# A change to a kernel

A Trainium2 kernel in raw Bass for eight cores. Each change is traced through the code before it is run; then its result is given, and at the end why.

## The inputs

From the reference program:

~~~python
D_MODEL = 1024
BATCH = 8
SEQ = 2048
DEPTH = 1
HEAD_DIM = 64
N_HEADS_A = 8
N_KV_A = 2
N_HEADS_B = 8
N_KV_B = 2
WIDTH_A = N_HEADS_A * HEAD_DIM
WIDTH_B = N_HEADS_B * HEAD_DIM
MIX_WIDTH = WIDTH_A + WIDTH_B
KV_A = N_KV_A * HEAD_DIM
KV_B = N_KV_B * HEAD_DIM
SPLIT_SIZES = (WIDTH_A, KV_A, KV_A, WIDTH_A, WIDTH_B, KV_B, KV_B, WIDTH_B)
IN_COLS = sum(SPLIT_SIZES)
Q_BLOCK = 128
WINDOW = 128
GRID_W = 64
ROPE_THETA = 10000.0
N_BUCKETS = 32
MAX_DISTANCE = 128
EPS = 1e-6
MASK_VALUE = -1e30
def setup_inputs(seed: int = 0) -> dict:
    key = jax.random.key(seed)
    ks = jax.random.split(key, 14)
    f32 = jnp.float32
    x = jax.random.normal(ks[0], (BATCH, SEQ, D_MODEL), f32)
    c = jax.random.normal(ks[1], (BATCH, D_MODEL), f32)
    w_ada = jax.random.normal(ks[2], (DEPTH, D_MODEL, 3 * D_MODEL), f32) * (0.3 * D_MODEL ** -0.5)
    b_ada = jax.random.normal(ks[3], (DEPTH, 3 * D_MODEL), f32) * 0.01
    g_pre = 1.0 + 0.05 * jax.random.normal(ks[4], (DEPTH, D_MODEL), f32)
    g_post = 1.0 + 0.05 * jax.random.normal(ks[5], (DEPTH, D_MODEL), f32)
    w_in = jax.random.normal(ks[6], (DEPTH, D_MODEL, IN_COLS), f32) * D_MODEL ** -0.5
    qn_a = 1.0 + 0.05 * jax.random.normal(ks[7], (DEPTH, HEAD_DIM), f32)
    kn_a = 1.0 + 0.05 * jax.random.normal(ks[8], (DEPTH, HEAD_DIM), f32)
    sink_b = jax.random.normal(ks[9], (DEPTH, N_HEADS_B), f32)
    w_out = jax.random.normal(ks[10], (DEPTH, MIX_WIDTH, D_MODEL), f32) * MIX_WIDTH ** -0.5
    rel_table = jax.random.normal(ks[11], (N_BUCKETS, N_HEADS_B), f32) * 0.5
    return {"x": x, "c": c, "w_ada": w_ada, "b_ada": b_ada, "g_pre": g_pre,
            "g_post": g_post, "w_in": w_in, "qn_a": qn_a, "kn_a": kn_a,
            "sink_b": sink_b, "w_out": w_out, "rel_table": rel_table}
~~~

## The kernel

This version passes the check below. Parts that the changes do not touch are left out, as marked.

~~~python
import contextlib
import numpy as np
import concourse.bass as bass
import concourse.mybir as mybir
from concourse.bass_utils import run_bass_kernel_spmd
F32 = mybir.dt.float32
BF16 = mybir.dt.bfloat16
AF = mybir.ActivationFunctionType
ALU = mybir.AluOpType
AX = mybir.AxisListType
S = 2048
D = 1024
NT = 16
KC = 8
EPS = 1e-6
N_CORES = 8
def _t5_bucket(rel):
    nb = 16
    max_exact = 8
    ret = (rel > 0).astype(np.int32) * nb
    n = np.abs(rel)
    nf = np.maximum(n, max_exact).astype(np.float32)
    large = max_exact + (np.log(nf / np.float32(max_exact)) / np.float32(np.log(128 / max_exact)) * np.float32(nb - max_exact)).astype(np.int32)
    large = np.minimum(large, nb - 1)
    return ret + np.where(n < max_exact, n, large)
def _constants():
    freqs = (10000.0 ** (-np.arange(0, 32, 2, dtype=np.float32) / 32)).astype(np.float32)
# ... lines 28 to 34 left out
    rope = np.tile(np.concatenate([cos_a, cos_b, sin_a, sin_b], axis=1), (4, 1)).astype(np.float32)
# ... lines 36 to 44 left out
    cbf = np.concatenate([np.eye(128, dtype=np.float32), sel_q, sel_k], axis=1)
    return dict(rope=np.ascontiguousarray(rope), onehot=onehot, madd8=madd8, cbf=np.ascontiguousarray(cbf))
def build_program():
    nc = bass.Bass("TRN2", target_bir_lowering=False)
    def din(name, shape):
        return nc.dram_tensor(name, list(shape), F32, kind="ExternalInput").ap()
# ... lines 51 to 69 left out
    out_d = nc.dram_tensor("out", [S, D], F32, kind="ExternalOutput").ap()
    row_t = nc.dram_tensor("row", [8, 512], F32, kind="Internal")
    scr_t = nc.dram_tensor("scr", [8, 128, 512], F32, kind="Internal")
    scr_d = scr_t.ap()
    bscr = nc.dram_tensor("bscr", [2, 128, 4, 3, 128], BF16, kind="Internal").ap()
# ... lines 75 to 79 left out
    with contextlib.ExitStack() as stack:
        TOTAL_WORDS = 52880
        big = stack.enter_context(nc.sbuf_tensor("big", [128, TOTAL_WORDS], F32))
        psum = stack.enter_context(nc.psum_tensor("psum", [128, 8, 512], F32))
        def sem(name):
            return stack.enter_context(nc.semaphore(name))
        off = [0]
        def region(words):
            o = off[0]
            off[0] += words
            return o
        o_hT = region(8192)
        o_G = region(8192)
        o_W = region(6144)
        o_QKA = region(5120)
        o_QB = region(4096)
        o_KB = region(1024)
# ... lines 97 to 100 left out
        o_A = region(4096)
        o_B = region(7680)
        o_SM = region(1024)
        assert off[0] <= TOTAL_WORDS
        def f32v(o, n, parts=slice(0, 128)):
            return big[parts, o:o + n]
        def bf16v(o, nwords, parts=slice(0, 128)):
            return big[parts, o:o + nwords].bitcast(BF16)
        hT = bf16v(o_hT, 8192).rearrange("p (k t) -> p k t", k=8)
        GT = bf16v(o_G, 8192).rearrange("p (k t) -> p k t", k=8)
        QKA = bf16v(o_QKA, 5120).rearrange("p (k t) -> p k t", k=5)
        QB = bf16v(o_QB, 4096).rearrange("p (k t) -> p k t", k=4)
        KB = bf16v(o_KB, 1024)
        V66 = bf16v(o_V, 2112).rearrange("p (s d) -> p s d", s=64)
        BT = f32v(o_BT, 3072).rearrange("p (h j) -> p h j", h=8)
        GG = f32v(o_GG, 1024)
# ... lines 117 to 121 left out
        SLOT_KB, SLOT_QB, SLOT_GB = 7, (8, 9, 10, 11), (0, 1, 2, 3)
        SLOT_GA = (4, 5, 6, 4)
        SLOT_WO = (11, 7, 8, 9, 10, 0, 1, 2)
        sm = [o_SM]
        def small(words):
            o = sm[0]
            sm[0] += words
            return o
        cbf = bf16v(small(192), 192)
        ident_bf, sel_q, sel_k = cbf[:, 0:128], cbf[:, 128:256], cbf[:, 256:384]
# ... lines 132 to 152 left out
        assert sm[0] <= o_SM + 1024
        wa32 = [f32v(o, 4096).rearrange("p (k n) -> p k n", k=8) for o in (o_G, o_G + 4096, o_hT, o_hT + 4096)]
        wk32 = f32v(o_G + 5120, 1024).rearrange("p (k n) -> p k n", k=8)
        wq32 = [f32v(o, 2048).rearrange("p (k n) -> p k n", k=8) for o in (o_G + 6144, o_G)]
        wv32 = f32v(o_G + 2048, 2048).rearrange("p (k n) -> p k n", k=8)
        wab = [bf16v(o_B + 3584 + i * 2048, 2048).rearrange("p (k n) -> p k n", k=8) for i in range(2)]
        xt = [f32v(o_QB + i * 1024, 1024) for i in range(7)] + [f32v(o_BT + 1544, 1024)]
        NXT = len(xt)
        cosT = f32v(o_A, 2048)
        sinT = f32v(o_A + 2048, 2048)
        xn = [bf16v(o_B + i * 512, 512) for i in range(4)] + [bf16v(o_G + 3072 + i * 512, 512) for i in range(4)]
        junk = bf16v(o_B + 2048, 512)
        sq = [bf16v(o_B + 2560 + i * 512, 512).rearrange("p (s t) -> p s t", s=2) for i in range(2)]
        rq = [f32v(o_B + 3584 + i * 512, 512) for i in range(2)]
        stage = [bf16v(o, 512).rearrange("p (s t) -> p s t", s=2) for o in (o_B + 4608, o_B + 5120, o_G + 2048, o_G + 2560)]
        o_t = (o_B + 5632, o_G)
        t1 = [f32v(o, 1024).rearrange("p (s t) -> p s t", s=2) for o in o_t]
        t2 = [f32v(o + 1024, 1024).rearrange("p (s t) -> p s t", s=2) for o in o_t]
        rel33 = big[0:32, o_BT:o_BT + 8]
        oh = big[0:32, o_BT + 8:o_BT + 520]
        frow = big[0:8, o_BT + 520:o_BT + 1032]
        madd = big[0:8, o_BT + 1032:o_BT + 1544]
        PT = [bf16v(o_A + i * 512, 512).rearrange("p (u q) -> p u q", u=2) for i in range(4)]
        On = f32v(o_A + 2048, 512)
        ident_f = f32v(o_A + 2560, 128)
        etmp = [f32v(o_A + 3072 + i * 512, 512) for i in range(2)]
        xg = [f32v(o_X + i * 512, 512) for i in range(2)]
        s4 = [f32v(o_B + i * 1536, 1536).rearrange("p (h j) -> p h j", h=4) for i in range(2)]
        P4 = [bf16v(o_B + 3072 + i * 768, 768).rearrange("p (h j) -> p h j", h=4) for i in range(2)]
        PTB = bf16v(o_B + 4608, 1536).rearrange("p (i c x) -> p i c x", i=8, c=3)
        T4 = [bf16v(o_B + 6144 + i * 768, 768).rearrange("p (s c x) -> p s c x", s=4, c=3) for i in range(2)]
        NXR = 6
        ytile = [f32v(o_QKA + i * 1024, 1024) for i in range(3)]
        hT_f = f32v(o_hT, 8192).rearrange("p (k w) -> p k w", k=8)
        xr = [hT_f[:, 4 * (i % 2):4 * (i % 2) + 4, 256 * (i // 2):256 * (i // 2) + 256] for i in range(NXR)]
        junk5 = PT[0]
        def bank(b, parts=slice(0, 128)):
            return psum[parts, b, :]
        def bank_bf(b):
            return psum[:, b, :].bitcast(BF16)
        def t_bank(nt, f):
            return (0, 1, 4, 5)[f] if nt == 0 else f % 2
        lo, hi = slice(0, 64), slice(64, 128)
        d_c, d_bada, d_gpre, d_gains, d_rope = sem("d_c"), sem("d_bada"), sem("d_gpre"), sem("d_gains"), sem("d_rope")
        d_rel, d_oh, d_madd, d_sink, d_cbf = sem("d_rel"), sem("d_oh"), sem("d_madd"), sem("d_sink"), sem("d_cbf")
        d_row, d_scr, d_bt, d_bgate, d_gpost = sem("d_row"), sem("d_scr"), sem("d_bt"), sem("d_bgate"), sem("d_gpost")
        d_wada = [sem(f"d_wada{i}") for i in range(4)]
        d_wgate = [sem(f"d_wgate{i}") for i in range(2)]
        d_xt = [sem(f"d_xt{i}") for i in range(NXT)]
        d_x2 = [sem(f"d_x2{i}") for i in range(NXT)]
        d_wk, d_wv = sem("d_wk"), sem("d_wv")
        d_wq = [sem(f"d_wq{i}") for i in range(2)]
        d_slot = [sem(f"d_slot{i}") for i in range(12)]
        d_wo = [sem(f"d_wo{i}") for i in range(8)]
        d_shuf = [sem(f"d_shuf{i}") for i in range(12)]
        d_bw = [sem(f"d_bw{i}") for i in range(2)]
        d_br = [sem(f"d_br{i}") for i in range(2)]
# ... lines 210 to 221 left out
        s_bqk, s_ttr, s_bts, s_bex, s_bes = sem("s_bqk"), sem("s_ttr"), sem("s_bts"), sem("s_bex"), sem("s_bes")
        s_bden, s_br, s_bn, s_bpv, s_bo = sem("s_bden"), sem("s_br"), sem("s_bn"), sem("s_bpv"), sem("s_bo")
        s_btr = sem("s_btr")
        s_y, s_ysq, s_yln, s_yrstd, s_yt, s_yadd = sem("s_y"), sem("s_ysq"), sem("s_yln"), sem("s_yrstd"), sem("s_yt"), sem("s_yadd")
        def rope_banks(r):
            return (2, 3) if r % 2 == 0 else (4, 5)
        def n_rt(r):
            return 11 * (r // 3) + (0, 3, 7)[r % 3]
        pre_jobs = [("kb", 0, 0), ("qb", 0, 0), ("qb", 1, 0), ("qb", 2, 0), ("qb", 3, 0), ("kb", 0, 1), ("kb", 0, 2), ("kb", 0, 3)]
        NP = len(pre_jobs)
        itersA = [(hp, qc, kb) for hp in range(4) for qc in range(4) for kb in range(NT)]
        nA = len(itersA)
        def a_banks(i):
            return (0, 1) if i % 2 == 0 else (2, 3)
        OB = (4, 5)
        def out_bank(tb):
            return (0, 2, 4)[tb % 3]
        nM = nA // 2
        others = [("gb", 3, 0)]
        for nt in range(1, 4):
            others += [("qb", j, nt) for j in range(4)] + [("gb", j, nt) for j in range(4)]
        work = [[] for _ in range(nM)]
        feats = []
        def place(m, job):
            feats.append(job)
            work[m].append(job + (0,))
            work[m + 1].append(job + (1,))
        for k, job in enumerate((("gb", 0, 0), ("gb", 1, 0), ("ga", 0, 0), ("gb", 2, 0))):
            place(2 * k, job)
        for G in range(1, 16):
            m0 = 8 * G
            if G >= 2:
                work[m0].append(("bpv", G - 2, 0, 0))
            work[m0 + 1].append(("atr", G - 1, 0, 0))
            if 2 * (G - 1) < len(others):
                place(m0 + 2, others[2 * (G - 1)])
            place(m0 + 4, ("ga", G // 4, G % 4))
            if 2 * (G - 1) + 1 < len(others):
                place(m0 + 6, others[2 * (G - 1) + 1])
            if G in (13, 14):
                work[m0 + 6].append(("g1", G - 13, 0, 0))
                work[m0 + 10].append(("g2", G - 13, 0, 0))
        number = {job: k for k, job in enumerate(feats)}
        gates = [job for job in feats if job[0] in ("ga", "gb")]
        gate_number = {job: k for k, job in enumerate(gates)}
        in_bank6 = [w[0:3] for ws in work for w in ws if w[3] == 0] + [("bpv", NT - 2, 0), ("atr", 15, 0), ("bpv", NT - 1, 0)]
        order6 = {job: k for k, job in enumerate(in_bank6)}
        def keys(n):
            return (1 if n == 0 else 0), (2 if n == NT - 1 else 3)
        def sp_program(e):
            for cb in range(4):
                e.dma_start(out=wa32[cb], in_=wada_v[cb]).then_inc(d_wada[cb], 16)
                for tb in ((0, 1), (2, 3), (), ())[cb]:
                    e.dma_start(out=xt[tb], in_=x_v[tb]).then_inc(d_xt[tb], 16)
            e.wait_ge(s_wc, 2)
            e.dma_start(out=wk32, in_=wk_d.rearrange("p (k n) -> p k n", k=8)).then_inc(d_wk, 16)
            for i in range(2):
                e.dma_start(out=wq32[i], in_=wq_d[i].rearrange("p (k n) -> p k n", k=8)).then_inc(d_wq[i], 16)
            for tb in range(4, 8):
                e.dma_start(out=xt[tb], in_=x_v[tb]).then_inc(d_xt[tb], 16)
            e.dma_start(out=wv32, in_=wv_d.rearrange("p (k n) -> p k n", k=8)).then_inc(d_wv, 16)
            e.wait_ge(s_xn, 4)
            for tb in range(8, 12):
                e.dma_start(out=xt[tb - 8], in_=x_v[tb]).then_inc(d_x2[tb - 8], 16)
            e.wait_ge(s_frow, 1)
            e.dma_start(out=row_t.ap(), in_=frow).then_inc(d_row, 16)
            for r in range(12):
                sp_shuffle(e, r, r // 3)
            e.dma_start(out=GG[0:1, :], in_=gpost_d).then_inc(d_gpost, 16)
            for n in range(NT):
                for hb in range(2):
                    sp_b_move(e, n, hb)
                if n == 10:
                    e.wait_ge(s_fev, number[("ga", 2, 3)] + 1)
                    e.dma_start(out=grow, in_=bgate_d).then_inc(d_bgate, 16)
                if 11 <= n < 14:
                    e.wait_ge(s_f, number[("ga", 3, n - 11)] + 1)
                    for tb in range(2 * (n - 11), 2 * (n - 11) + 2):
                        sp_xr(e, tb)
            for tb in range(NT - 1):
                e.wait_ge(s_yadd, tb + 1)
                e.dma_start(out=out_v[tb], in_=ytile[tb % 3]).then_inc(d_out[tb % 3], 16)
                if tb + NXR < NT:
                    sp_xr(e, tb + NXR)
            for u in range(2):
                e.wait_ge(s_yadd, NT + u)
                e.dma_start(out=out_v[NT - 1][:, u * 512:(u + 1) * 512], in_=ytile[(NT - 1) % 3][:, u * 512:(u + 1) * 512]).then_inc(d_out[(NT - 1) % 3], 16)
            for i in range(3):
                e.wait_ge(d_out[i], 16 * (len(range(i, NT, 3)) + (1 if i == (NT - 1) % 3 else 0)))
        def sp_b_move(e, n, hb):
            c0, c1 = keys(n)
            e.wait_ge(s_btr, 4 * n + 2 * hb + 2)
            if n >= 1:
                e.wait_ge(d_br[hb], 64 * n)
            e.dma_start(out=bscr[hb, :, :, c0:c1, :], in_=T4[hb][:, :, c0:c1, :]).then_inc(d_bw[hb], 16)
            e.wait_ge(d_bw[hb], 16 * (n + 1))
            if n >= 1:
                e.wait_ge(s_bpv, n)
            for s in range(4):
                e.dma_start(out=PTB[32 * s:32 * s + 32, 4 * hb:4 * hb + 4, c0:c1, :],
                            in_=bscr[hb, :, s, c0:c1, :].rearrange("(i a) c x -> a i c x", i=4)).then_inc(d_br[hb], 16)
        def sp_xr(e, tb):
            e.dma_start(out=xr[tb % NXR], in_=x_v[tb].rearrange("p (k w) -> p k w", k=4)).then_inc(d_xr[tb % NXR], 16)
        def sp_shuffle(e, r, nt):
            tsl = slice(nt * 512, (nt + 1) * 512)
            st = stage[r % 4]
            e.wait_ge(s_rst, r + 1)
            for q in range(4):
                if r % 3 == 0:
                    d0 = 64 * (q % 2) + 32 * (q // 2)
                    e.dma_start(out=QKA[d0:d0 + 32, 4, tsl], in_=st[32 * q:32 * q + 32, 0, :]).then_inc(d_shuf[r], 16)
                else:
                    for s in range(2):
                        d0 = 64 * (q // 2) + 32 * s
                        e.dma_start(out=QKA[d0:d0 + 32, 2 * (r % 3 - 1) + q % 2, tsl], in_=st[32 * q:32 * q + 32, s, :]).then_inc(d_shuf[r], 16)
        def pool_program(e):
            e.dma_start(out=cbf, in_=cbf_d).then_inc(d_cbf, 16)
            e.wait_ge(d_rope, 16)
            for tab, a0 in ((cosT, 0), (sinT, 96)):
                e.tensor_tensor(out=tab.rearrange("p (r c) -> p r c", r=32), in0=ropec[:, a0:a0 + 32].unsqueeze(2).broadcast_to([128, 32, 64]),
                                in1=ropec[:, a0 + 32:a0 + 96].unsqueeze(1).broadcast_to([128, 32, 64]), op=ALU.mult).then_inc(s_rtab, 1)
            e.wait_ge(d_wq[1], 16)
            e.tensor_copy(out=Wqkv[:, :, 384:640], in_=wq32[1]).then_inc(s_wq1, 1)
            pool_rope(e, 0)
            pool_rope(e, 1)
            e.wait_ge(s_xn, 8)
            for tb in range(12, 16):
# ... lines 349 to 369 left out
            for i in range(4):
                e.dma_start(out=wslot[SLOT_GB[i]], in_=wcol_v[9 + i]).then_inc(d_slot[SLOT_GB[i]], 16)
                if i < 3:
                    e.dma_start(out=wslot[SLOT_GA[i]], in_=wcol_v[5 + i]).then_inc(d_slot[SLOT_GA[i]], 16)
            for n in range(NT):
                for hb in range(2):
                    pool_b_norm(e, n, hb)
# ... lines 377 to 386 left out
                    if (n, hb) == (12, 1):
                        e.wait_ge(s_f, number[("gb", 1, 3)] + 1)
                        pool_wgate(e, 1, (0, 1))
                    if (n, hb) == (13, 0):
                        e.wait_ge(s_f, number[("gb", 3, 3)] + 1)
                        pool_wgate(e, 1, (2, 3))
                    if (n, hb) == (13, 1):
# ... lines 394 to 400 left out
                if n == 4:
                    e.wait_ge(s_f, number[("ga", 0, 3)] + 1)
                    e.dma_start(out=wslot[SLOT_GA[3]], in_=wcol_v[8]).then_inc(d_slot[SLOT_GA[3]], 16)
        def pool_wgate(e, n, pieces):
            for p in pieces:
                e.dma_start(out=wgate[n][:, 2 * p:2 * p + 2, :], in_=wada_v[4 + n][:, 2 * p:2 * p + 2, :]).then_inc(d_wgate[n], 16)
        def pool_wo(e, chunks):
            for ch in chunks:
                e.dma_start(out=woslot[SLOT_WO[ch]], in_=wout_v[:, ch, :]).then_inc(d_wo[ch], 16)
        def pool_xn(e, nt, tiles, r):
            e.wait_ge(s_radd, 2 * r + 2)
            e.wait_ge(s_rstd, nt + 1)
            e.wait_ge(s_T, 4 * (nt - 1))
            for i in tiles:
                tb = 4 * nt + i
                e.tensor_scalar(out=xn[4 * (nt % 2) + i], in0=xt[tb % NXT], scalar1=rstd1[:, tb:tb + 1], scalar2=1.0, op0=ALU.mult, op1=ALU.mult).then_inc(s_xn, 1)
        def pool_rope(e, r):
            a, b = t1[r % 2], t2[r % 2]
            e.wait_ge(s_rt, n_rt(r + 1))
            if r >= 1 and r % 3 < 2:
                e.wait_ge(s_radd, 2 * r)
            if r % 3 == 0:
                e.tensor_tensor(out=a[lo, 0, :], in0=a[lo, 0, :], in1=b[lo, 0, :], op=ALU.subtract).then_inc(s_radd, 1)
                e.wait_ge(s_radd, 2 * r + 1)
                e.tensor_tensor(out=a[hi, 0, :], in0=a[hi, 0, :], in1=b[hi, 0, :], op=ALU.add).then_inc(s_radd, 1)
            else:
                e.tensor_tensor(out=a[:, 0, :], in0=a[:, 0, :], in1=b[:, 0, :], op=ALU.subtract).then_inc(s_radd, 1)
                e.tensor_tensor(out=a[:, 1, :], in0=a[:, 1, :], in1=b[:, 1, :], op=ALU.add).then_inc(s_radd, 1)
        def pool_b_norm(e, n, hb):
            c0, c1 = keys(n)
            jsl = slice(128 * c0, 128 * c1)
            i0 = 8 * n + 4 * hb
            e.wait_ge(s_br, 2 * n + hb + 1)
            if n >= 1:
                e.wait_ge(s_btr, 4 * n + 2 * hb - 2)
            e.tensor_tensor(out=P4[hb][:, :, jsl], in0=s4[hb][:, :, jsl], in1=den[:, i0:i0 + 4].unsqueeze(2).broadcast_to([128, 4, 128 * (c1 - c0)]),
                            op=ALU.mult).then_inc(s_bn, 1)
        def pe_program(e):
# ... lines 439 to 443 left out
            for cb in range(4):
# ... lines 445 to 449 left out
                for j in range(4):
                    fc = cb * 4 + j
                    for kc in range(KC):
                        mm = e.matmul(bank(7)[:, fc:fc + 1], wab[cb % 2][:, kc, j * 128:(j + 1) * 128], cact_bf[:, kc:kc + 1],
                                      start=(kc == 0), stop=(kc == KC - 1))
                mm.then_inc(s_mod, 1)
            e.wait_ge(s_frow, 1)
            for nt in range(4):
# ... lines 458 to 475 left out
                pe_rope_sum(e, r + 2)
            for i in range(1, len(pre_jobs)):
                pe_pre(e, i)
            pe_a_qk(e, 0)
            pe_a_qk(e, 1)
            for m in range(nM):
# ... lines 482 to 486 left out
                pe_a_pv(e, 2 * m + 1)
                for k, a, b, part in work[m]:
                    if k == "bpv":
                        pe_b_pv(e, a)
                    elif k == "atr":
                        pe_a_tr(e, a)
                    elif k == "g1":
                        pe_gate(e, a)
                    elif k == "g2":
# ... lines 496 to 500 left out
            for tb in range(NT):
                pe_out(e, tb)
                if tb == 0:
                    pe_b_pv(e, NT - 2)
                if tb == 1:
                    pe_a_tr(e, 15)
                if tb == 8:
                    pe_b_pv(e, NT - 1)
        def pe_transpose(e, nt, fills):
            for f in fills:
                tps = bank_bf(t_bank(nt, f)).rearrange("p (k t) -> p k t", k=2)
                if nt >= 1:
                    e.wait_ge(s_hT, 2 * (4 * nt + f - 1))
                for i in range(4):
                    e.wait_ge(s_xn, 4 * nt + i + 1)
                    for k in range(2):
                        kc = 2 * f + k
                        mm = e.transpose(tps[:, k, i * 128:(i + 1) * 128], xn[4 * (nt % 2) + i][:, kc * 128:(kc + 1) * 128], ident_bf)
                mm.then_inc(s_T, 1)
        def pe_rope_proj(e, r, nt):
            ba, bb = rope_banks(r)
# ... lines 522 to 529 left out
            if r % 3 == 0:
                cols = ((ba, 0),)
            else:
                c0 = 128 + 256 * (r % 3 - 1)
                cols = ((ba, c0), (bb, c0 + 128))
            for b, c0 in cols:
                for kc in range(KC):
                    if r % 3 == 0:
                        e.wait_ge(s_hT, 8 * nt + kc + 1)
                    mm = e.matmul(bank(b), Wqkv[:, kc, c0:c0 + 128], hT[:, kc, tsl], start=(kc == 0), stop=(kc == KC - 1))
            mm.then_inc(s_rmm, 1)
        def pe_rope_sum(e, r):
            e.wait_ge(s_rsq, r + 1)
            if r >= 1:
                e.wait_ge(s_rln, r)
            if r % 3 == 0:
                e.matmul(bank(6), sel_k, sq[r % 2][:, 0, :], start=True, stop=True).then_inc(s_rss, 1)
            else:
                e.matmul(bank(6), sel_q, sq[r % 2][:, 0, :], start=True, stop=False)
                e.matmul(bank(6), sel_q, sq[r % 2][:, 1, :], start=False, stop=True).then_inc(s_rss, 1)
        def pe_v(e, i):
            if i == 0:
                e.wait_ge(s_wv, 1)
                e.wait_ge(s_a1, 1)
            if i >= 1:
                e.wait_ge(s_vev, i)
            for half in range(2):
                tb = 2 * i + half
                for kc in range(KC):
                    mm = e.matmul(bank(7)[:, half * 256:(half + 1) * 256], hT[:, kc, tb * 128:(tb + 1) * 128], Wqkv[:, kc, 640:896],
                                  start=(kc == 0), stop=(kc == KC - 1))
            mm.then_inc(s_v, 1)
        def pe_pre(e, i):
            k, j, nt = pre_jobs[i]
            slot = SLOT_KB if k == "kb" else SLOT_QB[j]
            if nt == 0:
                e.wait_ge(d_slot[slot], 16)
            if i < 2:
                e.wait_ge(s_hT, 32)
            if i >= 2:
                e.wait_ge(s_pfe, i - 1)
            for kc in range(KC):
                mm = e.matmul(bank(i % 2), wslot[slot][:, kc, :], hT[:, kc, nt * 512:(nt + 1) * 512], start=(kc == 0), stop=(kc == KC - 1))
            mm.then_inc(s_pf, 1)
        def pe_a_qk(e, i):
            hp, qc, kb = itersA[i]
            sL, sU = a_banks(i)
            if hp == 0 and qc == 0 and kb % 4 == 0:
                e.wait_ge(d_shuf[3 * (kb // 4)], 64)
            if hp % 2 == 0 and kb == 0:
                e.wait_ge(d_shuf[3 * qc + 1 + hp // 2], 128)
            if i == 0:
# ... lines 582 to 590 left out
        def pe_a_pv(e, i):
            hp, qc, kb = itersA[i]
            g = i // NT
            pt = PT[i % 4]
            if i == 0:
# ... lines 596 to 598 left out
            for u in range(2):
                if kb == 0 and g >= 1:
                    e.wait_ge(s_apc, 2 * g - 1 + u)
                for t in range(4):
                    mm = e.matmul(bank(OB[u])[:, 66 * t:66 * t + 65], pt[:, u, 128 * t:128 * t + 128], V66[:, 4 * kb + u, 0:65],
                                  start=(kb == 0 and t == 0), stop=(kb == NT - 1 and t == 3))
            mm.then_inc(s_pv, 1)
        def pe_a_tr(e, g):
            pe_wait_bank6(e, ("atr", g, 0))
            if g == 0:
                e.wait_ge(s_init, 7)
            e.wait_ge(s_apc, 2 * g + 2)
            for t in range(4):
                mm = e.transpose(bank(6)[:, 128 * t:128 * t + 128], On[:, 128 * t:128 * t + 128], ident_f)
            mm.then_inc(s_atr, 1)
        def pe_wait_bank6(e, job):
            k = order6[job]
            if k == 0:
                e.wait_ge(s_rln, 12)
                return
            kind, a, b = in_bank6[k - 1]
            if kind == "bpv":
                e.wait_ge(s_bo, 2 * a + 2)
            elif kind == "atr":
                e.wait_ge(s_ap, a + 1)
            elif kind == "g1":
                e.wait_ge(s_gr, 2 * a + 1)
            elif kind == "g2":
                e.wait_ge(s_gg, a + 1)
            else:
                e.wait_ge(s_fev, number[(kind, a, b)] + 1)
        def pe_feat(e, k, j, nt, part):
            if k == "qb":
                slot = SLOT_QB[j]
            elif k == "gb":
                slot = SLOT_GB[j]
                if nt == 0 and part == 0:
                    e.wait_ge(d_slot[slot], 16)
            else:
                slot = SLOT_GA[j]
                if nt == 0 and part == 0:
                    e.wait_ge(d_slot[slot], 32 if j == 3 else 16)
            if part == 0:
                pe_wait_bank6(e, (k, j, nt))
            for kc in range(4 * part, 4 * part + 4):
                mm = e.matmul(bank(6), wslot[slot][:, kc, :], hT[:, kc, nt * 512:(nt + 1) * 512], start=(kc == 0), stop=(kc == KC - 1))
            if part == 1:
                mm.then_inc(s_f, 1)
        def pe_gate(e, n):
            e.wait_ge(d_wgate[n], 64)
            pe_wait_bank6(e, ("g1", n, 0))
            for kc in range(KC):
                mm = e.matmul(bank(6, slice(0, 1)), cact_bf[:, kc:kc + 1], wgate[n][:, kc, :], start=(kc == 0), stop=(kc == KC - 1))
            mm.then_inc(s_g1, 1)
        def pe_gate_bcast(e, n):
            pe_wait_bank6(e, ("g2", n, 0))
            e.wait_ge(s_gr, 2 * n + 2)
            e.matmul(bank(6), ones_f[0:1, :], grow[:, n * 512:(n + 1) * 512], start=True, stop=True).then_inc(s_g2, 1)
        def pe_b_qk(e, n, h):
            j, parts = 2 * (h // 4) + h % 2, (lo, hi)[(h // 2) % 2]
            c0, c1 = keys(n)
            ksl = slice(128 * (n - 1 + c0), 128 * (n - 1 + c1))
            qsl = slice(128 * n, 128 * (n + 1))
            if n == 0 and h == 0:
                e.wait_ge(s_pfe, NP)
                e.wait_ge(s_vev, 8)
            else:
                e.wait_ge(s_ttr, 8 * n + h)
            if h == 0 and n % 4 == 0 and n >= 4:
                e.wait_ge(s_fev, number[("qb", 3, n // 4)] + 1)
            e.matmul(bank(7)[:, 0:128 * (c1 - c0)], QB[parts, j, qsl], KB[parts, ksl], start=True, stop=True).then_inc(s_bqk, 1)
        def pe_b_pv(e, n):
            c0, c1 = keys(n)
            pe_wait_bank6(e, ("bpv", n, 0))
            for hb in range(2):
                e.wait_ge(d_br[hb], 64 * (n + 1))
            for c in range(c0, c1):
                for u, parts in ((0, lo), (1, hi)):
                    mm = e.matmul(bank(6, parts).rearrange("p (i x) -> p i x", i=8), V66[:, 4 * (n - 1 + c) + 2 + u, 0:64], PTB[:, :, c, 64 * u:64 * u + 64],
                                  start=(c == c0), stop=(c == c1 - 1))
            mm.then_inc(s_bpv, 1)
        def pe_out(e, tb):
            b0 = out_bank(tb)
            if tb % 4 == 0:
                e.wait_ge(s_ap, 13 + tb // 4)
            e.wait_ge(s_bo, 2 * tb + 2)
            if tb < 2:
                e.wait_ge(s_exp, nA - 1 + tb)
            if tb == 2:
                e.wait_ge(s_apc, 2 * 16)
            if tb >= 3:
                e.wait_ge(s_yt, tb - 2)
            for n in range(2):
                for ch in range(8):
                    mm = e.matmul(bank(b0 + n), GT[:, ch, tb * 128:(tb + 1) * 128], woslot[SLOT_WO[ch]][:, n * 512:(n + 1) * 512],
                                  start=(ch == 0), stop=(ch == 7))
            mm.then_inc(s_y, 1)
        def act_program(e):
            e.dma_start(out=c_sb, in_=cT_d).then_inc(d_c, 16)
            e.dma_start(out=badaT, in_=badaT_d).then_inc(d_bada, 16)
            e.dma_start(out=gpreT, in_=gpreT_d).then_inc(d_gpre, 16)
            e.dma_start(out=ropec, in_=rope_d).then_inc(d_rope, 16)
            e.dma_start(out=gains, in_=gains_d).then_inc(d_gains, 16)
            e.dma_start(out=rel33, in_=rel_d).then_inc(d_rel, 16)
            e.dma_start(out=oh, in_=onehot_d).then_inc(d_oh, 16)
            e.dma_start(out=madd, in_=madd8_d).then_inc(d_madd, 16)
# ... lines 705 to 724 left out
            for nt in range(1, 4):
# ... lines 726 to 735 left out
                act_rope_rq(e, r + 2)
            for i in range(len(pre_jobs)):
                act_pre(e, i)
            for m in range(nM + 2):
# ... lines 740 to 742 left out
                if 1 <= m <= nM:
                    act_b_exp(e, (m - 1) // 8, (m - 1) % 8)
                for k, a, b, part in (work[m - 2] if m >= 2 else ()):
                    if k in ("ga", "gb") and part == 1:
                        act_tanh(e, k, a, b)
            for tb in range(NT):
                b0 = out_bank(tb)
                yps = psum[:, b0:b0 + 2, :]
# ... lines 751 to 756 left out
        def act_x(e, nt, tiles):
            for i in tiles:
                tb = 4 * nt + i
                e.wait_ge(d_xt[tb] if tb < NXT else d_x2[tb - NXT], 16)
                if tb >= 1:
                    e.wait_ge(s_sq1, tb)
# ... lines 763 to 769 left out
        def act_rope_sq(e, r):
            ba, bb = rope_banks(r)
            e.wait_ge(s_rmm, r + 1)
            if r >= 2:
                e.wait_ge(s_rss, r - 1)
            if r % 3 == 0:
                e.activation(out=sq[r % 2][:, 0, :], in_=bank(ba), func=AF.Square).then_inc(s_rsq, 1)
            else:
                e.activation(out=sq[r % 2], in_=psum[:, ba:ba + 2, :], func=AF.Square).then_inc(s_rsq, 1)
        def act_rope_rq(e, r):
            e.wait_ge(s_rss, r + 1)
            if r >= 2:
                e.wait_ge(s_rst, r - 1)
            e.activation(out=rq[r % 2], in_=bank(6), func=AF.Ln, scale=1.0 / 64, bias=EPS).then_inc(s_rln, 1)
            e.wait_ge(s_rln, r + 1)
            e.activation(out=rq[r % 2], in_=rq[r % 2], func=AF.Exp, scale=-0.5).then_inc(s_rrq, 1)
        def act_v(e, i):
            e.wait_ge(s_v, i + 1)
            e.activation(out=V66[:, 8 * i:8 * i + 8, 0:64], in_=bank(7).rearrange("p (s d) -> p s d", s=8), func=AF.Copy).then_inc(s_vev, 1)
        def act_pre(e, i):
            k, j, nt = pre_jobs[i]
            tsl = slice(nt * 512, (nt + 1) * 512)
            e.wait_ge(s_pf, i + 1)
            if i == 0:
                e.wait_ge(s_xn, NT)
            e.activation(out=KB[:, tsl] if k == "kb" else QB[:, j, tsl], in_=bank(i % 2), func=AF.Copy).then_inc(s_pfe, 1)
        def act_a_exp(e, i):
            sL, sU = a_banks(i)
            e.wait_ge(s_qk, i + 1)
            if i == 0:
                e.wait_ge(s_rt, n_rt(12))
            if i >= 4:
                e.wait_ge(s_pv, i - 3)
            e.activation(out=PT[i % 4], in_=psum[:, sL:sL + 2, :], func=AF.Exp, scale=0.125).then_inc(s_exp, 1)
        def act_tanh(e, k, j, nt):
            g = gate_number[(k, j, nt)]
            e.wait_ge(s_fev, number[(k, j, nt)] + 1)
            if g >= 2:
                e.wait_ge(s_gt, g - 1)
            e.activation(out=etmp[g % 2], in_=xg[g % 2], func=AF.Tanh, scale=0.5).then_inc(s_tanh, 1)
        def act_b_exp(e, n, h):
            c0, c1 = keys(n)
            jsl = slice(128 * c0, 128 * c1)
            t = s4[h // 4][:, h % 4, jsl]
            e.wait_ge(s_ttr, 8 * n + h + 1)
            e.activation(out=t, in_=t, func=AF.Exp, scale=-1.0, bias=nm[:, 8 * n + h:8 * n + h + 1], accum_out=den[:, 8 * n + h:8 * n + h + 1]).then_inc(s_bex, 1)
            if h % 4 == 3:
                i0 = 8 * n + h - 3
                e.wait_ge(s_bts, 2 * n + h // 4 + 1)
                e.activation(out=es[:, i0:i0 + 4], in_=es[:, i0:i0 + 4], func=AF.Exp).then_inc(s_bes, 1)
        def dve_program(e):
            e.memset(V66.rearrange("p (b u) d -> p b u d", u=4)[:, :, 0:2, 64:65], 1.0).then_inc(s_init, 1)
            e.memset(ss1, 0.0).then_inc(s_init, 1)
            e.memset(ss5, 0.0).then_inc(s_init, 1)
# ... lines 824 to 885 left out
            e.tensor_copy(out=ident_f, in_=ident_bf).then_inc(s_init, 1)
            e.wait_ge(d_shuf[10], 128)
            e.wait_ge(d_shuf[11], 128)
            e.wait_ge(d_bt, 16)
            e.wait_ge(s_nsink, 1)
            for m in range(nM + 5):
                G, k8 = m // 8, m % 8
                if m < nM:
                    dve_b_scores(e, G, k8)
                if m < nM and k8 == 7:
                    dve_a_norm(e, G)
                for k, a, b, part in (work[m] if m < nM else ()):
                    if k == "bpv":
                        dve_b_out(e, a)
                    elif k == "atr":
                        dve_a_post(e, a)
                    elif k == "g1":
                        dve_gate_row(e, a)
                    elif k == "g2":
                        dve_gate_copy(e, a)
                    elif part == 1:
                        dve_feat(e, k, a, b)
                for k, a, b, part in (work[m - 3] if 3 <= m < nM + 3 else ()):
                    if k in ("ga", "gb") and part == 1:
                        dve_gt(e, k, a, b)
                if m >= 2 and m - 2 < nM and (m - 2) % 4 == 3:
                    dve_b_den(e, (m - 2) // 8, ((m - 2) % 8) // 4)
                if m >= 8 and 1 <= k8 <= 4:
                    dve_b_tr(e, G - 1, (k8 - 1) // 2, (k8 - 1) % 2)
            for tb in range(NT):
                dve_y(e, tb)
                if tb == 0:
                    dve_b_out(e, NT - 2)
                if tb == 1:
                    dve_a_post(e, 15)
                if tb == 8:
                    dve_b_out(e, NT - 1)
        def dve_y(e, tb):
            b0, yi, xi = out_bank(tb), tb % 3, tb % NXR
            e.wait_ge(s_yrstd, tb + 1)
            if tb >= 3:
                e.wait_ge(d_out[yi], 16 * (tb // 3))
            if tb < NT - 1:
                e.scalar_tensor_tensor(out=ytile[yi].rearrange("p (u q) -> p u q", u=2), in0=psum[:, b0:b0 + 2, :], scalar=rstd5[:, tb:tb + 1],
                                       in1=GG.rearrange("p (u q) -> p u q", u=2), op0=ALU.mult, op1=ALU.mult).then_inc(s_yt, 1)
                e.wait_ge(s_yt, tb + 1)
                e.wait_ge(d_xr[xi], 16 * (tb // NXR + 1))
                y4 = ytile[yi].rearrange("p (k w) -> p k w", k=4)
                e.tensor_tensor(out=y4, in0=y4, in1=xr[xi], op=ALU.add).then_inc(s_yadd, 1)
                return
            e.wait_ge(d_xr[xi], 16 * (tb // NXR + 1))
            for u in range(2):
                usl = slice(u * 512, (u + 1) * 512)
                e.scalar_tensor_tensor(out=ytile[yi][:, usl], in0=bank(b0 + u), scalar=rstd5[:, tb:tb + 1], in1=GG[:, usl],
                                       op0=ALU.mult, op1=ALU.mult).then_inc(s_yt, 1)
                e.wait_ge(s_yt, tb + 1 + u)
                y2 = ytile[yi][:, usl].rearrange("p (k w) -> p k w", k=2)
                e.tensor_tensor(out=y2, in0=y2, in1=xr[xi][:, 2 * u:2 * u + 2, :], op=ALU.add).then_inc(s_yadd, 1)
        def dve_cast(e, cb):
            ks = slice(0, 8 if cb < 3 else 5)
            e.wait_ge(d_wada[cb], 16)
            if cb >= 2:
                e.wait_ge(s_mod, cb - 1)
            e.tensor_copy(out=wab[cb % 2][:, ks, :], in_=wa32[cb][:, ks, :]).then_inc(s_wc, 1)
        def dve_hT(e, nt, fills):
            for f in fills:
                src = bank_bf(t_bank(nt, f)).rearrange("p (k t) -> p k t", k=2)
                e.wait_ge(s_T, 4 * nt + f + 1)
                for k in range(2):
                    kc = 2 * f + k
                    e.tensor_scalar(out=hT[:, kc, nt * 512:(nt + 1) * 512], in0=src[:, k, :], scalar1=a1[:, kc:kc + 1], scalar2=modT[:, kc:kc + 1],
                                    op0=ALU.mult, op1=ALU.add).then_inc(s_hT, 1)
        def dve_rope_t(e, r, nt):
# ... lines 959 to 968 left out
            if r % 3 == 0:
# ... lines 970 to 972 left out
                e.scalar_tensor_tensor(out=b[hi, 0, :], in0=bank(ba, lo), scalar=g[lo], in1=sinT[lo, tsl], op0=ALU.mult, op1=ALU.mult).then_inc(s_rt, 1)
            else:
                gf, gs = gains[:, 0:1], gains[:, 1:2]
                e.scalar_tensor_tensor(out=a[:, 0, :], in0=bank(ba), scalar=gf, in1=cosT[:, tsl], op0=ALU.mult, op1=ALU.mult).then_inc(s_rt, 1)
# ... lines 977 to 979 left out
        def dve_rope_out(e, r):
            e.wait_ge(s_radd, 2 * r + 2)
            e.wait_ge(s_rrq, r + 1)
            if r >= 4:
                e.wait_ge(d_shuf[r - 4], 64 if (r - 4) % 3 == 0 else 128)
            if r % 3 == 0:
                e.tensor_tensor(out=stage[r % 4][:, 0, :], in0=t1[r % 2][:, 0, :], in1=rq[r % 2], op=ALU.mult).then_inc(s_rst, 1)
            else:
                e.tensor_tensor(out=stage[r % 4], in0=t1[r % 2], in1=rq[r % 2].unsqueeze(1).broadcast_to([128, 2, 512]), op=ALU.mult).then_inc(s_rst, 1)
        def dve_a_norm(e, g):
            ops = psum[:, OB[0]:OB[1] + 1, 0:264].rearrange("p u (t d) -> p u t d", t=4)
            o4 = On.rearrange("p (t u d) -> p t u d", t=4, u=2)
            e.wait_ge(s_pv, NT * (g + 1))
            e.reciprocal(out=rc.rearrange("p (u t) -> p u t", u=2), in_=ops[:, :, :, 64]).then_inc(s_ar, 1)
            e.wait_ge(s_ar, g + 1)
            if g >= 1:
                e.wait_ge(s_atr, g)
            for u in range(2):
                e.tensor_tensor(out=o4[:, :, u, :], in0=ops[:, u, :, 0:64], in1=rc[:, 4 * u:4 * u + 4].unsqueeze(2).broadcast_to([128, 4, 64]),
                                op=ALU.mult).then_inc(s_apc, 1)
        def dve_a_post(e, g):
            hp, qc = g // 4, g % 4
            qsl = slice(qc * 512, (qc + 1) * 512)
            e.wait_ge(s_atr, g + 1)
            e.wait_ge(s_gt, gate_number[("ga", hp, qc)] + 1)
            e.tensor_tensor(out=GT[:, hp, qsl], in0=bank(6), in1=GT[:, hp, qsl], op=ALU.mult).then_inc(s_ap, 1)
        def dve_feat(e, k, j, nt):
            tsl = slice(nt * 512, (nt + 1) * 512)
            e.wait_ge(s_f, number[(k, j, nt)] + 1)
            if k == "qb":
                e.tensor_copy(out=QB[:, j, tsl], in_=bank(6)).then_inc(s_fev, 1)
            else:
                g = gate_number[(k, j, nt)]
                if g >= 2:
                    e.wait_ge(s_gt, g - 1)
                e.tensor_copy(out=xg[g % 2], in_=bank(6)).then_inc(s_fev, 1)
        def dve_gt(e, k, j, nt):
            g = gate_number[(k, j, nt)]
            e.wait_ge(s_tanh, g + 1)
            e.scalar_tensor_tensor(out=GT[:, j if k == "ga" else 4 + j, nt * 512:(nt + 1) * 512], in0=etmp[g % 2], scalar=1.0, in1=xg[g % 2],
                                   op0=ALU.add, op1=ALU.mult).then_inc(s_gt, 1)
        def dve_gate_row(e, n):
            nsl = slice(n * 512, (n + 1) * 512)
            e.wait_ge(d_bgate, 16)
            e.wait_ge(d_gpost, 16)
            e.wait_ge(s_g1, n + 1)
            e.tensor_tensor(out=grow[:, nsl], in0=bank(6, slice(0, 1)), in1=grow[:, nsl], op=ALU.add).then_inc(s_gr, 1)
            e.wait_ge(s_gr, 2 * n + 1)
            e.tensor_tensor(out=grow[:, nsl], in0=grow[:, nsl], in1=GG[0:1, nsl], op=ALU.mult).then_inc(s_gr, 1)
        def dve_gate_copy(e, n):
            e.wait_ge(s_g2, n + 1)
            e.tensor_copy(out=GG[:, n * 512:(n + 1) * 512], in_=bank(6)).then_inc(s_gg, 1)
        def dve_b_scores(e, n, h):
            hb = h // 4
            c0, c1 = keys(n)
            jsl = slice(128 * c0, 128 * c1)
            e.wait_ge(s_bqk, 8 * n + h + 1)
            if n >= 1 and h % 4 == 0:
                e.wait_ge(s_bn, 2 * (n - 1) + hb + 1)
            e.tensor_tensor_reduce(out=s4[hb][:, h % 4, jsl], in0=bank(7)[:, 0:128 * (c1 - c0)], in1=BT[:, h, jsl], scale=-0.125,
                                   scalar=nsink[:, h:h + 1], op0=ALU.add, op1=ALU.min, accum_out=nm[:, 8 * n + h:8 * n + h + 1]).then_inc(s_ttr, 1)
            if h % 4 == 3:
# ... lines 1042 to 1044 left out
        def dve_b_den(e, n, hb):
            i0 = 8 * n + 4 * hb
            k = 2 * n + hb
            e.wait_ge(s_bex, 4 * k + 4)
            e.wait_ge(s_bes, k + 1)
            e.tensor_tensor(out=den[:, i0:i0 + 4], in0=den[:, i0:i0 + 4], in1=es[:, i0:i0 + 4], op=ALU.add).then_inc(s_bden, 1)
            e.wait_ge(s_bden, k + 1)
            e.reciprocal(out=den[:, i0:i0 + 4], in_=den[:, i0:i0 + 4]).then_inc(s_br, 1)
        def dve_b_out(e, n):
            nsl = slice(128 * n, 128 * (n + 1))
            e.wait_ge(s_bpv, n + 1)
            if n % 4 == 0:
                e.wait_ge(s_gt, gate_number[("gb", 3, n // 4)] + 1)
            for g in range(2):
                gt5 = GT[:, 4 + 2 * g:6 + 2 * g, nsl].rearrange("p j (i b) -> p j i b", b=32)
                src = bank(6)[:, 256 * g:256 * g + 256].rearrange("p (i j b) -> p j i b", i=4, j=2)
                e.tensor_tensor(out=gt5, in0=src, in1=gt5, op=ALU.mult).then_inc(s_bo, 1)
        def dve_b_tr(e, n, hb, half):
            c0, c1 = keys(n)
            e.wait_ge(s_bn, 2 * n + hb + 1)
            if n >= 1:
                e.wait_ge(d_bw[hb], 16 * n)
            src = P4[hb].rearrange("p h (c j) -> p c h j", c=3)[:, c0:c1, :, 64 * half:64 * half + 64]
            dst = T4[hb][:, 2 * half:2 * half + 2, c0:c1, :].rearrange("p s c (h b) -> p (c h) s b", h=4)
            e.transpose(out=dst, in_=src).then_inc(s_btr, 1)
        with nc.Block() as block:
            @block.sync
            def _(e):
                sp_program(e)
            @block.gpsimd
            def _(e):
                pool_program(e)
            @block.tensor
            def _(e):
                pe_program(e)
            @block.scalar
            def _(e):
                act_program(e)
            @block.vector
            def _(e):
                dve_program(e)
    mybir.codegen_inst_isa_subclasses(nc)
    return nc
def _host_inputs(x, c, w_ada, b_ada, g_pre, g_post, w_in, qn_a, kn_a, sink_b, w_out, rel_table):
# ... lines 1089 to 1103 left out
    qa, ka, va, ga = w_in[:, 0:512], w_in[:, 512:640], w_in[:, 640:768], w_in[:, 768:1280]
    qb, kb, vb, gb = w_in[:, 1280:1792], w_in[:, 1792:1920], w_in[:, 1920:2048], w_in[:, 2048:2560]
# ... lines 1106 to 1112 left out
    def by_partition(w):
        return np.ascontiguousarray(w.reshape(8, 128, -1).transpose(1, 0, 2).reshape(128, -1))
# ... lines 1115 to 1122 left out
    gains[:, 0] = np.tile(qn[first], 4)
    gains[:, 1] = np.tile(qn[second], 4)
# ... lines 1125 to 1150 left out
_NC_CACHE = {}
def kernel(x, c, w_ada, b_ada, g_pre, g_post, w_in, qn_a, kn_a, sink_b, w_out, rel_table):
    in_maps = _host_inputs(x, c, w_ada, b_ada, g_pre, g_post, w_in, qn_a, kn_a, sink_b, w_out, rel_table)
    if "nc" not in _NC_CACHE:
        _NC_CACHE["nc"] = build_program()
    nc = _NC_CACHE["nc"]
    res = run_bass_kernel_spmd(nc, in_maps, core_ids=list(range(N_CORES)))
    out = np.stack([np.asarray(r["out"], np.float32) for r in res.results], axis=0)
    return out
~~~

## The check

Each version is built for the chip and then run in the instruction-level simulator with its race detector on. The run must end, and the outputs must be finite and agree with the reference within bounds. A version can fail by a data race, a semaphore race, a deadlock, NaN or inf, wrong values, a read of memory that it has not written, or a refusal by the build. The simulator fills memory that was never written with NaN and refuses most reads of bytes that still belong to an earlier tile.

## Change 1, to the kernel above

~~~diff
--- before.py
+++ after.py
@@ -179,7 +179,9 @@
         xg = [f32v(o_X + i * 512, 512) for i in range(2)]
         s4 = [f32v(o_B + i * 1536, 1536).rearrange("p (h j) -> p h j", h=4) for i in range(2)]
         P4 = [bf16v(o_B + 3072 + i * 768, 768).rearrange("p (h j) -> p h j", h=4) for i in range(2)]
-        PTB = bf16v(o_B + 4608, 1536).rearrange("p (i c x) -> p i c x", i=8, c=3)
+        ptb_main, ptb_gate, ptb_qk = [bf16v(o, 1536).rearrange("p (i c x) -> p i c x", i=8, c=3) for o in (o_B + 4608, o_G + 2048, o_QKA)]
+        def PTB(n):
+            return ptb_main if n % 2 == 0 else ptb_gate if n < 7 else ptb_qk
         T4 = [bf16v(o_B + 6144 + i * 768, 768).rearrange("p (s c x) -> p s c x", s=4, c=3) for i in range(2)]
         NXR = 6
         ytile = [f32v(o_QKA + i * 1024, 1024) for i in range(3)]
@@ -246,21 +248,21 @@
             feats.append(job)
             work[m].append(job + (0,))
             work[m + 1].append(job + (1,))
-        for k, job in enumerate((("gb", 0, 0), ("gb", 1, 0), ("ga", 0, 0), ("gb", 2, 0))):
+        for k, job in enumerate((("gb", 0, 0), ("ga", 0, 0), ("gb", 1, 0), ("gb", 2, 0))):
             place(2 * k, job)
         for G in range(1, 16):
             m0 = 8 * G
+            work[m0].append(("atr", G - 1, 0, 0))
+            if 2 * (G - 1) < len(others):
+                place(m0 + 1, others[2 * (G - 1)])
+            place(m0 + 3, ("ga", G // 4, G % 4))
+            if 2 * (G - 1) + 1 < len(others):
+                place(m0 + 5, others[2 * (G - 1) + 1])
+            if G in (13, 14):
+                work[m0 + 5].append(("g1", G - 13, 0, 0))
+                work[m0 + 9].append(("g2", G - 13, 0, 0))
             if G >= 2:
-                work[m0].append(("bpv", G - 2, 0, 0))
-            work[m0 + 1].append(("atr", G - 1, 0, 0))
-            if 2 * (G - 1) < len(others):
-                place(m0 + 2, others[2 * (G - 1)])
-            place(m0 + 4, ("ga", G // 4, G % 4))
-            if 2 * (G - 1) + 1 < len(others):
-                place(m0 + 6, others[2 * (G - 1) + 1])
-            if G in (13, 14):
-                work[m0 + 6].append(("g1", G - 13, 0, 0))
-                work[m0 + 10].append(("g2", G - 13, 0, 0))
+                work[m0 + 7].append(("bpv", G - 2, 0, 0))
         number = {job: k for k, job in enumerate(feats)}
         gates = [job for job in feats if job[0] in ("ga", "gb")]
         gate_number = {job: k for k, job in enumerate(gates)}
@@ -315,10 +317,10 @@
                 e.wait_ge(d_br[hb], 64 * n)
             e.dma_start(out=bscr[hb, :, :, c0:c1, :], in_=T4[hb][:, :, c0:c1, :]).then_inc(d_bw[hb], 16)
             e.wait_ge(d_bw[hb], 16 * (n + 1))
-            if n >= 1:
-                e.wait_ge(s_bpv, n)
+            if n >= 2:
+                e.wait_ge(s_bpv, n - 1)
             for s in range(4):
-                e.dma_start(out=PTB[32 * s:32 * s + 32, 4 * hb:4 * hb + 4, c0:c1, :],
+                e.dma_start(out=PTB(n)[32 * s:32 * s + 32, 4 * hb:4 * hb + 4, c0:c1, :],
                             in_=bscr[hb, :, s, c0:c1, :].rearrange("(i a) c x -> a i c x", i=4)).then_inc(d_br[hb], 16)
         def sp_xr(e, tb):
             e.dma_start(out=xr[tb % NXR], in_=x_v[tb].rearrange("p (k w) -> p k w", k=4)).then_inc(d_xr[tb % NXR], 16)
@@ -674,7 +676,7 @@
                 e.wait_ge(d_br[hb], 64 * (n + 1))
             for c in range(c0, c1):
                 for u, parts in ((0, lo), (1, hi)):
-                    mm = e.matmul(bank(6, parts).rearrange("p (i x) -> p i x", i=8), V66[:, 4 * (n - 1 + c) + 2 + u, 0:64], PTB[:, :, c, 64 * u:64 * u + 64],
+                    mm = e.matmul(bank(6, parts).rearrange("p (i x) -> p i x", i=8), V66[:, 4 * (n - 1 + c) + 2 + u, 0:64], PTB(n)[:, :, c, 64 * u:64 * u + 64],
                                   start=(c == c0), stop=(c == c1 - 1))
             mm.then_inc(s_bpv, 1)
         def pe_out(e, tb):
@@ -910,8 +912,8 @@
                         dve_gt(e, k, a, b)
                 if m >= 2 and m - 2 < nM and (m - 2) % 4 == 3:
                     dve_b_den(e, (m - 2) // 8, ((m - 2) % 8) // 4)
-                if m >= 8 and 1 <= k8 <= 4:
-                    dve_b_tr(e, G - 1, (k8 - 1) // 2, (k8 - 1) % 2)
+                if m >= 8 and k8 in (0, 2, 3, 4):
+                    dve_b_tr(e, G - 1, k8 // 3, (0, 0, 1, 0, 1)[k8])
             for tb in range(NT):
                 dve_y(e, tb)
                 if tb == 0:
~~~

### Trace

1. The diff, hunk by hunk.
   - `PTB` becomes three views of 1536 words: `ptb_main` at o_B+4608 (even n), `ptb_gate` at o_G+2048 (n = 1, 3, 5), `ptb_qk` at o_QKA (n = 7, 9, 11, 13, 15).
   - The order of the first four gate jobs changes, and the `work` lists move: `atr` to m0, other jobs to m0+1 and m0+5, `ga` to m0+3, `g1`/`g2` to m0+5 and m0+9, `bpv` to m0+7. This touches bank 6 and `number`, `gate_number`, `order6`.
   - `sp_b_move`: the wait `s_bpv >= n` for n >= 1 becomes `s_bpv >= n - 1` for n >= 2, and the DMA goes to `PTB(n)`.
   - `pe_b_pv` reads `PTB(n)`.
   - `dve_b_tr` moves to k8 = 0, 2, 3, 4.

2. Bank 6 schedule. For G = 1: `atr 0` at m = 8, `others[0]` at 9 and 10, `ga` at 11 and 12, `others[1]` at 13 and 14. For G = 2, `bpv 0` lands at 23, after the part at 22. `len(others)` is 1 + 3·8 = 25, so at G = 13 index 24 is placed at m0+1, index 25 is not, and `g1` has m0+5 free. Its `g2` at m0+9 = 8·14+1 meets index 26, which does not exist. No two groups interleave in bank 6. `order6` is derived from the same lists in the same order, so `pe_wait_bank6` names the true predecessor.

3. Can the moved jobs deadlock? `dve_a_post(0)` at m = 8 waits for gate (ga,0,0): placed at m = 2, part 1 at 3, `dve_gt` at m = 6. For G = 5, (ga,1,0) is placed at 35 under G = 4, its `dve_gt` comes at 39, and the post at 40 follows. `dve_b_out(4)` at m = 55 needs (gb,3,1), which is `others[8]`, placed at m = 41. `dve_b_out(0)` at 23 needs (gb,3,0), placed at 9. Each producer comes earlier on every queue.

4. The transpose move. `k8 // 3` gives 0, 0, 1, 1 for 0, 2, 3, 4, and the tuple gives halves 0, 1, 0, 1, so each (hb, half) occurs once. For hb = 0, `dve_b_den` runs at k8 = 5 of the previous block, before k8 = 0. For hb = 1 it runs at k8 = 1, before k8 = 3. `s_btr` order still matches `4 * n + 2 * hb + 2`. For n = 15 the trips are m = 128, 130, 131, 132, and the range ends at 133. All occur.

5. The wait in `sp_b_move`. Even n reuse `ptb_main`: n = 2 waits `s_bpv >= 1`, so bpv 0 has finished; n = 14 waits 13, so bpv 12 has finished. For odd n = 3, 2 covers bpv 1. For n = 9, 8 covers bpv 7. Two-deep reuse is covered. The `d_br[hb]` wait of 64·n stays. A cycle through T4 is also ruled out: `dve_b_tr(n)` waits `d_bw` 16·n, which needs only b_move(n-1) issued, and SP reaches that after waits on bpv up to n-4 in b_move(n-2); those precede on PE.

6. `ptb_gate`, words 2048 to 3583 of o_G. Earlier tenants: `stage[2]`, `stage[3]` (2048 to 3071) and `xn[4]` (3072 to 3583), with `wa32[0]` and then `wv32` before them. DVE waits `d_shuf[10]` and `d_shuf[11]` before its main loop, and `dve_rope_out` for r = 6, 7, 10, 11 waits the shuffles of 2, 3, 6, 7. `xn[4]` is last read by the nt = 3 transposes, whose `s_T` DVE waits in `dve_hT`. The DMA for n = 1 follows `s_btr`, so these are behind it. Later tenants: GT rows k = 2 and the first half of k = 3, each row being 1024 words. (ga,2,0) is placed at m = 67. The last reader, bpv 5, is at m = 63, and bank 6's chain (`s_bo` 12) precedes later features, so `dve_gt` at m = 71 comes after it.

7. `ptb_qk`, words 0 to 1535 of o_QKA. These are QKA row 0 and half of row 1. `sp_shuffle` puts rows 0 and 1 under r % 3 == 1, and the wait `d_shuf[3 * qc + 1 + hp // 2]` ties those to hp 0 and 1, i.e. i < 128. The body of `pe_a_qk` is left out, so the operand is not printed. The n = 7 DMA needs the transposes at m = 64 onward, which follow `s_bqk` 64 from late in m = 63. Nothing printed suggests a later read. The front of the lifetime appears covered.

8. The back of that lifetime: who else owns o_QKA? `ytile = [f32v(o_QKA + i * 1024, 1024) for i in range(3)]`. So `ytile[0]` is words 0 to 1023 and `ytile[1]` is 1024 to 2047; both overlap `ptb_qk`. When is `ptb_qk` last used? n = 15 is odd and at least 7, so `PTB(15)` is `ptb_qk`, and the PE tail says `if tb == 8: pe_b_pv(e, NT - 1)`. Meanwhile `dve_y(0)` writes `ytile[0]`.

9. Does anything hold `dve_y(0)` back until bpv 15? Its waits are `s_yrstd >= 1`, `s_yt >= 1` on its own first instruction, and `d_xr[0] >= 16`; for tb < 3 there is no `d_out` wait. `s_yrstd` derives from `pe_out(0)`, which needs `s_ap` 13, `s_bo` 2 and `s_exp`, none from bpv 15 or `d_br` of n = 15. The only wait on that fill is in `pe_b_pv(15)`, after `pe_out(8)`. The SP fill waits `s_btr >= 62` or 64, `d_br` 960, its own `d_bw` 256 and `s_bpv >= 14`; none concerns `s_yt`. Thus the DMA write into o_QKA words 0 to 1535 and DVE's write of `ytile[0]` are unordered.

10. The reader is worse off. `pe_out(8)` waits `s_yt >= 6`, so before bpv 15 is issued DVE has written `ytile[0]` for tb 0 and 3, and `ytile[1]` for 1 and 4. Whichever of fill and y(0) comes first, the probabilities share bytes with output rows. Furthermore `dve_y(6)` writes `ytile[0]` after `pe_out(6)` and is not ordered against the PE reads of `PTB(15)`; its `d_out[0] >= 32` wait concerns only the output DMAs of tb 0 and 3. The Trainium skill's architecture page says engines synchronize only through semaphores, so queue positions on different engines do not close this.

11. What is met first: the unordered DMA write (n = 15) against DVE's `ytile[0]` and `ytile[1]` writes comes before any compared value. The clobbered probabilities would otherwise give wrong values in the last 128 rows, perhaps NaN. No deadlock was found. The forecast is a data race on o_QKA.

Verdict before the run: it fails with a data race (chance of passing: 3 in 100).

### Result

The version failed with a data race.

~~~text
RaceCondition: Single-core race (core 0)
WRITE(big) without proper synchronization with prior op WRITE(big) which is DVE instruction #707, but this WRITE is only synchronized with DVE instructions through #704. The current op is SDMA packets on HWDGE queue of SP (qSPDynamicHW) engines 0,1,2,3,4,5,6,7,8,9,10,11,12,13,14,15 (#260 on engine 0).
Prior Instruction I-8664 : DVE TensorScalarPtr out=[dt.float32@big_set+22528:[[52880, 128], [1, 1024]]] in=[dt.float32@psum_set:[[4096, 128], [1, 1024]], dt.float32@big_set+52068:[[52880, 128], [1, 1]], dt.float32@big_set+32768:[[52880, 128], [1, 1024]]] op0=AluOpType.mult reverse0=False op1=AluOpType.mult reverse1=False apply_transpose=False is_tensor_scalar_addr=False is_scalar_tensor_tensor=True is_tensor_tensor_scan=False negate_second_output=False  update:S[s_yt]++1
Current Instruction I-443 :  SP DMACopy out=[dt.bfloat16@big_set+45056:[[105760, 32], [384, 4], [1, 256]]] in=[dt.bfloat16@bscr_set:[[1536, 32], [49152, 4], [1, 256]]] queue=qSPDynamicHW mode=Copy oob_is_err=True cce_op=AluOpType.bypass single_packet=False ant_dge_precooked=True  update:S[d_br0]+=16
~~~

## Trying a fix

Steps 8 and 9 found it: DVE #707 is `dve_y(0)` writing `ytile[0]` at word 22528, and the `d_br0` DMA at bf16 offset 45056 is the fill of `PTB(15)`. A repair needs bytes beyond `ytile[2]`; QKA words 3072 to 4607 keep the early fill.

~~~diff
--- before.py
+++ after.py
@@ -180,7 +180,7 @@
         s4 = [f32v(o_B + i * 1536, 1536).rearrange("p (h j) -> p h j", h=4) for i in range(2)]
         P4 = [bf16v(o_B + 3072 + i * 768, 768).rearrange("p (h j) -> p h j", h=4) for i in range(2)]
-        ptb_main, ptb_gate, ptb_qk = [bf16v(o, 1536).rearrange("p (i c x) -> p i c x", i=8, c=3) for o in (o_B + 4608, o_G + 2048, o_QKA)]
+        ptb_main, ptb_gate, ptb_qk, ptb_last = [bf16v(o, 1536).rearrange("p (i c x) -> p i c x", i=8, c=3) for o in (o_B + 4608, o_G + 2048, o_QKA, o_QKA + 3072)]
         def PTB(n):
-            return ptb_main if n % 2 == 0 else ptb_gate if n < 7 else ptb_qk
+            return ptb_main if n % 2 == 0 else ptb_gate if n < 7 else ptb_qk if n < NT - 1 else ptb_last
         T4 = [bf16v(o_B + 6144 + i * 768, 768).rearrange("p (s c x) -> p s c x", s=4, c=3) for i in range(2)]
         NXR = 6
~~~

`PTB(15)` no longer meets any `ytile`. The new bytes are QKA rows 3 and 4, last read by the final QK matmuls; `dve_a_norm(15)` waits `s_pv` 256 before the transposes that release this fill. The last `ptb_qk` read is bpv 13, whose `s_bpv` 14 DVE awaits before `dve_y(0)`. The space ends at word 4608 of 5120. A left-out tenant of these rows is the remaining risk, and a small one. Chance of passing: 90 in 100.

The patched version passed the check.

The run confirms that the new bytes bring no race or wrong value in the simulator; it was not run on a chip. The patch cures the fault and gives up nothing of the change. "A repair needs bytes beyond `ytile[2]`" is too strong: `ptb_main` for n = 15 would also do, if that fill waited for `s_bpv >= 15`, at the cost of its early start. That QKA's last readers are QK matmuls rests on the left-out body of `pe_a_qk`.

## Why change 1 failed

The rule that decides is the check's own: two writes of the same bytes on different engines need a semaphore path between them, and the fill's waits reach no `dve_y`. Before the change every fill went to o_B + 4608, which no `ytile` touches. A chip would be harmed (not run): the skill's architecture page says engines synchronize only through semaphores, so the fill can overwrite an output tile, or DVE the probabilities.

The trace in hindsight. The forecast was right. Steps 8 and 9 decided it.

Step 5 is false where it says `dve_b_tr(n)` "needs only b_move(n-1) issued" after waits on "bpv up to n-4": `d_bw` 16·n needs that store complete, and for hb = 1 SP has first passed the hb = 0 wait `s_bpv >= n - 2`, which is bpv n-3. That bpv is still earlier on PE, so no cycle follows.

Step 7 on QKA's readers and step 9 on what feeds `s_yrstd` rested on left-out lines. The result settles the fill against `ytile[0]`; the `dve_y(6)` hazard of step 10 was not shown by a run, and the patched version does not have it, since `PTB(15)` shares no word with a `ytile` there.

To carry over. When a change lets a buffer live in a region that other views share, check its last fill and last read, tail trips included, against every later owner's first write, and look for a semaphore between them.
